# A change to a kernel

A Trainium2 kernel in raw Bass. Each change is traced through the code before it is run; then its result is given, and at the end why.

## The inputs

From the reference program:

~~~python
D_MODEL = 1024
BATCH = 1
SEQ = 1024
DEPTH = 1
DEC_BATCH = 8
DEC_SEQ = 4
PAST_LEN = 1024
PAGE_SIZE = 128
HEAD_DIM = 128
HEADS_PER_GROUP = 4
GROUP_WINDOWS = (128, 512, 2048)
GROUP_DILATIONS = (1, 4, 16)
N_GROUPS = 3
N_HEADS_A = N_GROUPS * HEADS_PER_GROUP
ATT_WIDTH = N_HEADS_A * HEAD_DIM
MERGE_WIDTH = HEADS_PER_GROUP * HEAD_DIM
ATT_SCALE = HEAD_DIM ** -0.5
LRU_WIDTH = D_MODEL
LRU_BLOCKS = 16
LRU_BLOCK = LRU_WIDTH // LRU_BLOCKS
CONV_WIDTH = 4
RG_C = 8.0
D_FF = 4 * D_MODEL
PLE_DIM = 256
REL_BUCKETS = 32
REL_MAX_DIST = 2048
NORM_EPS = 1e-6
NEG_INF = -1e30
SPLITS = (ATT_WIDTH, 2 * ATT_WIDTH, 3 * ATT_WIDTH, 3 * ATT_WIDTH + LRU_WIDTH,
          3 * ATT_WIDTH + 2 * LRU_WIDTH, 3 * ATT_WIDTH + 2 * LRU_WIDTH + D_MODEL)
IN_WIDTH = 3 * ATT_WIDTH + 2 * LRU_WIDTH + 2 * D_MODEL
kernel_name = 'dilated_swa_rglru_hybrid_step'
~~~

The reference program's inputs, by name, type and shape:

~~~text
x_prompt: float32 [1, 1024, 1024]
x_sample: float32 [8, 4, 1024]
p_prompt: float32 [1, 1, 1024, 256]
p_sample: float32 [1, 8, 4, 256]
cache_kv1: float32 [1, 8, 128, 2, 4, 128]
cache_kv2: float32 [1, 8, 512, 2, 4, 128]
cache_kv3: float32 [1, 8, 1024, 2, 4, 128]
state_conv: float32 [1, 8, 3, 1024]
state_lru: float32 [1, 8, 1024]
rel_bias: float32 [32, 12]
g_mix: float32 [1, 1024]
w_in: float32 [1, 1024, 8704]
g_q: float32 [1, 128]
g_k: float32 [1, 128]
w_oa: float32 [1, 512, 1024]
w_conv: float32 [1, 4, 1024]
b_conv: float32 [1, 1024]
w_rg_a: float32 [1, 16, 64, 64]
b_rg_a: float32 [1, 1024]
w_rg_i: float32 [1, 16, 64, 64]
b_rg_i: float32 [1, 1024]
lam: float32 [1, 1024]
w_ob: float32 [1, 1024, 1024]
w_o: float32 [1, 1024, 1024]
g_mlp: float32 [1, 1024]
w_up: float32 [1, 1024, 4096]
w_down: float32 [1, 4096, 1024]
g_ple: float32 [1, 1024]
w_ple_gate: float32 [1, 1024, 1024]
w_ple_in: float32 [1, 256, 1024]
~~~

## The kernel

This version passes the check below. Parts that the changes do not touch are left out, as marked.

~~~python
import math
from contextlib import ExitStack
import numpy as np
import concourse.bass as bass
from concourse import mybir
ALU = mybir.AluOpType
ACT = mybir.ActivationFunctionType
F32 = mybir.dt.float32
F32R = mybir.dt.float32r
AX_X = mybir.AxisListType.X
P = 128
D = 1024
KD = D // P
# ... lines 14 to 16 left out
T = NP_ + NS
NCH = 3
CH = T // NCH
HD = 128
HG = 4
# ... lines 22 to 33 left out
TOEP = 384
# ... lines 35 to 38 left out
TH = T // 2
QT = TH // 2
NPAIR = 16
NBLK = 8
NDP = 4
NU = NPAIR + NBLK * NDP
NPIECE = 7 * NU
OPERAND = {1: 0, 2: 1, 3: 2, 5: 3, 6: 4, 7: 5, 4: 6}
HORDER = ((0, 1), (1, 2), (4, 6), (5, 7), (3, 5), (2, 3), (6, 4))
STAGES = (0, 1, 2, 0, 1, 2, 0, 1, 2, 0, 1, 2, 0, 2, 1, 2)
NQ = 3 * HG * NG + KD
# ... lines 50 to 84 left out
def build(nc, a):
    with ExitStack() as ctx:
# ... lines 87 to 103 left out
        X = alloc("x_res", [P, KD, T])
# ... lines 105 to 108 left out
        def vcol(name, k):
            return vec[:, VEC[name] + k:VEC[name] + k + 1]
# ... lines 111 to 114 left out
        x2_dram = nc.dram_tensor("x2_dram", (KD, P, T), F32, kind="Internal").ap()
        hid_dram = nc.dram_tensor("hid_dram", (NBLK, P, 7, 2, TH), F32, kind="Internal").ap()
        att_dram = nc.dram_tensor("att_dram", (HG + 1, P, T), F32, kind="Internal").ap()
        shared.update(
# ... lines 119 to 121 left out
            x2_dram=x2_dram, hid_dram=hid_dram)
# ... lines 123 to 126 left out
            shared["S"][n] = sem("p_" + n)
# ... lines 128 to 158 left out
def prologue(nc, ctx, a, shared):
    sem, ident, ones, vec, clam, c_eps = \
        shared["sem"], shared["ident"], shared["ones"], shared["vec"], shared["clam"], shared["c_eps"]
    act_hi, act_lo, X, vcol, lt = shared["act_hi"], shared["act_lo"], shared["X"], shared["vcol"], shared["lam_tmp"]
# ... lines 163 to 166 left out
    S = shared["S"]
    x_loaded = [S[f"tile{k}_loaded"] for k in range(KD)]
    def placed(name, at, shape, dt=F32):
        return nc.alloc_sbuf_tensor_at(name, shape, dt, offset=at)
# ... lines 171 to 187 left out
    def part(c):
# ... lines 189 to 191 left out
    def sync(sp):
# ... lines 193 to 197 left out
        def expand(g):
            for h in range(HG):
                row = bias_dram[g, h]
                src = bass.AP(row.tensor, row.offset, [[0, P], [1, TOEP]])
# ... lines 202 to 235 left out
        for at, fill in ((shared["m_all"], 0.0), (shared["s_all"], 1.0), (shared["L"], 0.0)):
# ... lines 237 to 301 left out
    def vector(dve):
# ... lines 303 to 344 left out
        def chain(ins):
            n[0] += 1
            ins.then_inc(S["lam_v"], 1)
            dve.wait_ge(S["lam_v"], n[0])
# ... lines 349 to 354 left out
        for odd in (13, 11, 9, 7, 5, 3, 1):
# ... lines 356 to 402 left out
def attention(nc, ctx, a, shared):
# ... lines 404 to 406 left out
    NSTEP = HG * NG
    LAST = NSTEP + 2
    w_raw, w_hi, w_lo = shared["ring"]
    X, R = shared["X"], shared["R"]
# ... lines 411 to 413 left out
    lo_at = shared["cursor"][0]
# ... lines 415 to 418 left out
    hi_at = shared["cursor"][0]
# ... lines 420 to 447 left out
    S = shared["S"]
# ... lines 449 to 453 left out
        S[n] = sem("at_" + n)
    def wait(eng, name, n):
        if n > 0:
            eng.wait_ge(S[name], n)
# ... lines 458 to 474 left out
        at = c * CH // R
# ... lines 476 to 509 left out
    def sync(sp):
        def load_w(b):
            wait(sp, "whi", b - 1)
            wait(sp, "wlo", b - 1)
            src = a["w_qkv"][b] if b < 3 * NSTEP else a["w_ga"][b - 3 * NSTEP].rearrange("p (k c) -> p k c", k=KD) if b < NQ else \
# ... lines 515 to 589 left out
    def gpsimd(pool):
        def split_lo(b):
            pool.wait_ge(S["whi"], b + 1)
            nk = KD if b < NQ else HG
            pool.tensor_tensor(w_lo[:, b % 2, 0:nk], w_raw[:, b % 2, 0:nk], w_hi[:, b % 2, 0:nk].bitcast(F32), ALU.subtract).then_inc(S["wlo"], 1)
# ... lines 595 to 598 left out
    def scalar(act):
# ... lines 600 to 698 left out
        def split_head(j):
# ... lines 700 to 706 left out
            src = att_raw[:, j] if j < HG - 1 else o0[j % 2][:]
# ... lines 708 to 712 left out
    def vector(dve):
        def normalise(s, i):
# ... lines 715 to 726 left out
            for dst, at in chunk_places(qkt[s % 2][:, kind], None, g, c):
                ins = dve.scalar_tensor_tensor(out=dst, in0=as_placed(pj[i % 3], at, g), scalar=gqk[:, kind:kind + 1],
# ... lines 729 to 752 left out
        def maxima(s, p):
# ... lines 754 to 766 left out
            for x, u in enumerate(us):
                r, nb = rows(u), keys(g, u)[1]
                if u == TL:
                    nk = NS + CK[g]
                    src, b = pSS[:, 0:nk], bias_s[:, 0:nk]
                else:
                    nk = nb * P
                    src = pS[:, x * 256:x * 256 + nk]
# ... lines 775 to 795 left out
        def over_groups(op, jj, g, done):
            src = e[:, 0] if g == 1 else mx
# ... lines 798 to 815 left out
        def weigh(jj, g):
            dve.wait_ge(S["ex"], jj + 1)
            dst = o_of(jj, g)
            dve.tensor_tensor(dst[:], dst[:], e[:, g], ALU.mult).then_inc(S["prod"], 1)
        def combine(jj, part):
# ... lines 821 to 824 left out
            dst, og = o0[jj % 2], o_of(jj, g)
# ... lines 826 to 830 left out
        def split_head(j):
# ... lines 832 to 834 left out
            src = att_raw[:, j] if j < HG - 1 else o0[j % 2][:]
# ... lines 836 to 1026 left out
class Units:
# ... lines 1028 to 1031 left out
        self.at = {p: n for n, p in enumerate(self.order)}
# ... lines 1033 to 1044 left out
        at = -1
# ... lines 1046 to 1050 left out
    def block(self, r):
        return (r - NPAIR) // NDP
    def hidden_after(self, n):
# ... lines 1054 to 1060 left out
        dp, y = divmod(y, 7)
# ... lines 1062 to 1066 left out
        self.at = {p: n for n, p in enumerate(self.order)}
        self.slot, self.before, count = {}, {}, [0, 0]
# ... lines 1069 to 1074 left out
        self.block, self.sources = {}, []
# ... lines 1076 to 1081 left out
def dense(nc, ctx, a, shared):
    cursor = shared["cursor"]
    alloc, sem, ones, vec, clam, c_eps, vcol = \
        shared["alloc"], shared["sem"], shared["ones"], shared["vec"], shared["clam"], shared["c_eps"], shared["vcol"]
    act_hi, act_lo, att_dram, act_at = shared["act_hi"], shared["act_lo"], shared["att_dram"], shared["act_at"]
    X, (w_raw, w_hi, w_lo) = shared["X"], shared["ring"]
# ... lines 1088 to 1090 left out
    G = [alloc(f"tmp{n}", [P, T]) for n in range(4)]
    b_hi_at = cursor[0]
    b_hi = alloc("b_hi", [P, KD, T], F32R)
    Z = nc.alloc_sbuf_tensor_at("z", [P, KD, T], F32, offset=cursor[0])
    b_lo = alloc("b_lo", [P, KD, T], F32R)
# ... lines 1096 to 1123 left out
    def placed(name, at, shape, dt=F32):
        return nc.alloc_sbuf_tensor_at(name, shape, dt, offset=at)
    tile, half = 4 * T, 4 * 2 * KD * T // 8
    hi_at = {o: b_hi_at + 2 * half * y for y, o in enumerate((0, 1, 4, 5))}
    hi_at.update({o: act_at + 2 * half * y for y, o in enumerate((3, 2, 6))})
    lo_at = {o: at + half for o, at in hi_at.items()}
    spare_at = act_at + 6 * half
    oh = {o: placed(f"op{o}_hi", hi_at[o], [P, 4, TH], F32R) for o in range(7)}
    ol = {o: placed(f"op{o}_lo", lo_at[o], [P, 4, TH], F32R) for o in range(7)}
    ot = {o: placed(f"op{o}_raw", lo_at[o], [P, 4, TH]) for o in (4, 5)}
    stage = [placed(f"hid_stage{y}", at, [P, 8, TH]) for y, at in
             enumerate((spare_at, shared["x_at"], shared["x_at"] + 4 * tile))]
    hraw = placed("hid_raw", spare_at, [P, 4, T])
    ring_at = shared["x_at"] + KD * tile
    up_raw = [placed(f"up_raw{y}", at, [P, 4, 4, P]) for y, at in enumerate((ring_at, g_at))]
    dn_raw = [placed(f"dn_raw{y}", at, [P, 4, 2, P]) for y, at in enumerate((ring_at + 4096, g_at))]
    up_sum = placed("up_sum", g_at + 2 * tile, [P, 2, 4, P])
    dn_sum = placed("dn_sum", g_at + 2 * tile, [P, 2, 2, P])
    up_hi, up_lo = (placed(n, ring_at + at, [P, 4, 4, P], F32R) for n, at in (("up_hi", 8192), ("up_lo", 16384)))
# ... lines 1143 to 1154 stand in the diff
    R = shared["R"]
    NB = NQ + len(R.sources)
    at, slot, before, block, done = R.at, R.slot, R.before, R.block, R.done
    S = shared["S"]
    for n in ("x0_loaded x1_loaded g_loaded "
# ... lines 1160 to 1163 left out
              "ghi glo cv rows xc_hi xc_lo la ex_a th asq qd root_b ix bd h0m h0a h0z scan z save "
              "z_hi z_lo u u_hi u_lo "
              "sqr ssq b_hi b_lo tot tot_s ln rstd "
              "op_hi op_lo whi_p wlo_p strip "
# ... lines 1168 to 1174 stand in the diff
        "e7": ("v_out", 36), "e3": ("rs_done", 72), "hx": ("lns", 4), "hid_hi": ("ln_done", 72),
        "e2": ("max_done", 60), "e5": ("normed", 72), "e4": ("o_ready", 60), "relu": ("p_norm", 60),
        "tsum": ("rcp_done", 60), "hid_lo": ("nmax_done", 60), "op_raw": ("vt_done", 36), "wsum": ("newb", 12),
    }
    S.update({n: S[old] for n, (old, count) in again.items()})
    def since(name, n):
        return S[name], again[name][1] + n if name in again else n
    def wait(eng, name, n):
        if n > 0:
            eng.wait_ge(S[name], n)
    def wait_evicted(eng, name, m):
        p = (name, m)
        eng.wait_ge(S[f"ev{slot[p]}"], before[p] + 1)
# ... lines 1188 to 1194 left out
    def c2(ap):
        return ap.rearrange("p (c t) -> p c t", c=2)
# ... lines 1197 to 1200 left out
    def weights(b):
        if b == block["gt", 0]:
            return gt_hi, gt_lo
        return w_hi[:, b % 2], w_lo[:, b % 2]
    def chain(r, m):
        at = {2: 6, 7: 0, 4: 0}.get(m, 4 - 2 * (r % 2))
        return psum[:, at:at + 2, 0:QT]
# ... lines 1208 to 1211 left out
    def piece(n):
        r, m = U.order[n]
        src = sums(r)[:, m - 5] if m in (5, 6) else raw(r)[:, {1: 0, 2: 1, 7: 2, 4: 3, 3: 1}[m]]
        hi, lo = (up_hi, up_lo) if r < NPAIR else (dn_hi, dn_lo)
        return src, hi[:, U.slot[n]], lo[:, U.slot[n]]
    def staged(r):
# ... lines 1218 to 1223 stand in the diff
        return oh[o][:, at:at + 2], ol[o][:, at:at + 2]
    def k2(ap):
        return ap.rearrange("p (k t) -> p k t", k=2)
    def residual(r, m):
        dp = (r - NPAIR) % NDP
        k, t = {1: (0, 0), 2: (0, 0), 3: (0, 1), 4: (1, 0), 5: (1, 1), 6: (1, 0), 7: (1, 1)}[m]
        return X[:, 2 * dp + k, t * TH:(t + 1) * TH]
# ... lines 1231 to 1233 left out
    def sync(sp):
        def load_w(b):
# ... lines 1236 to 1238 left out
            sp.dma_start(w_raw[:, b % 2, 0:nk], a["w_" + name][m].rearrange("p (k c) -> p k c", k=nk)).then_inc(S[f"w{b % 2}_loaded"], 16)
# ... lines 1240 to 1251 left out
        def store_y(m):
            sp.wait_ge(S["y"], m + 1)
            sp.dma_start(a["y_t"][:, m], X[:, m]).then_inc(S["y_stored"], 16)
        def load_x(m):
            if m < 2:
                wait(sp, "u", KD - 1 + m)
            else:
                sp.wait_ge(*since(f"x2_{m % 2}", 16 * (m // 2)))
                sp.wait_ge(*since("hx", m - 1))
                sp.wait_ge(S["sqr"], m - 1)
            sp.dma_start(G[2 + m % 2][:], a["x_t"][:, m]).then_inc(S[f"x{m % 2}_loaded"], 16)
        def store_x2(m):
            wait_evicted(sp, "wo", m)
            sp.dma_start(x2_dram[m], G[2 + m % 2][:]).then_inc(S[f"x2_{m % 2}"], 16)
        def load_unit(r):
            y = r % 2
            src = a["w_us"][r] if r < NPAIR else a["w_ds"][r - NPAIR]
            if r == 0:
                sp.wait_ge(S["whi"], block["wo", KD - 1] + 1)
                sp.wait_ge(S["wlo"], block["wo", KD - 1] + 1)
            elif r == 1:
                sp.wait_ge(S["ssq"], KD - 1)
            else:
                sp.wait_ge(S["wlo_p"], U.done(r - 2, 4))
            sp.dma_start(raw(r)[:, 0:2], src[:, 0:2]).then_inc(S[f"raw{y}a"], 16)
# ... lines 1277 to 1327 stand in the diff
            sp.wait_ge(S["strip"], NPIECE)
            for k in range(KD):
                sp.dma_start(pe_out[k][:], shared["pe_dram"][k]).then_inc(S[f"tile{k}_loaded"], 16)
        for name, m in R.order:
            if (name, m) == ("gt", 0):
                feed()
            if (name, m) in block and block[name, m] + 2 < NB and (name, m) not in (("wo", KD - 2), ("wo", KD - 1)):
                load_w(block[name, m] + 2)
# ... lines 1336 to 1352 left out
        for c in range(NCH):
            sp.wait_ge(S["y"], KD + c)
            part = slice(c * CH, (c + 1) * CH)
            sp.dma_start(a["y_t"][:, KD - 1, part], X[:, KD - 1, part]).then_inc(S["y_stored"], 16)
# ... lines 1357 to 1361 left out
    def tensor(pe):
        def product(name, m, hi, lo, ready=None, aside=False):
# ... lines 1364 to 1366 left out
            if (name, m) == ("gt", 0):
                for x in (2, 3, 4, 5):
                    pe.wait_ge(*since(f"e{x}", NU))
# ... lines 1370 to 1378 left out
            for k in range(nk):
# ... lines 1380 to 1383 left out
                for w, x in ((whi, lo), (whi, hi), (wlo, hi)):
                    for c in range(NCH):
                        part = slice(c * CH, (c + 1) * CH)
                        at = x[k][:, part] if name == "gt" else x[:, k, part]
# ... lines 1388 to 1394 stand in the diff
        def sample_sums():
            pe.wait_ge(S["ln"], 3)
            pe.matmul(pair[:, 0, 0:NS], ones[:], ssq3[:, NP_:T], start=True, stop=True).then_inc(S["tot_s"], 1)
        def column_quarters():
            pe.wait_ge(S["ssq"], KD)
            pe.wait_ge(*since("e2", 1))
            for q in range(4):
                ins = pe.matmul(psum[:, (2, 3, 6, 7)[q], 0:QT], ones[:], G[1][:, q * QT:(q + 1) * QT], start=True, stop=True)
            ins.then_inc(S["tot"], 1)
        def strip(r, m):
            n = U.at[r, m]
            whi, wlo = piece(n)[1:]
            o, j = OPERAND[m], [k for _, k in HORDER].index(m)
            at = 0 if r < NPAIR else 2 * (U.block(r) % 2)
# ... lines 1409 to 1479 left out
    def scalar(act):
# ... lines 1481 to 1565 left out
        def scaled(m):
            wait_evicted(act, "wo", m)
            act.activation(X[:, m], G[2 + m % 2][:], ACT.Copy, scale=vcol("g_mlp", m)).then_inc(S["hx"], 1)
            act.wait_ge(*since("hx", m + 1))
        def squared(m):
            if m == 0:
                act.wait_ge(S["u"], KD)
            wait(act, "ssq", m)
            dst = G[0] if m < KD - 1 else sq_last
            act.activation(dst[:], G[2 + m % 2][:], ACT.Square).then_inc(S["sqr"], 1)
        def operand_hi(o, k):
            src, need = {0: (X[:, 2 * k, 0:TH], 0), 1: (X[:, 2 * k + 1, 0:TH], 0), 5: (ot[5][:, k], 1), 3: (X[:, 2 * k, TH:T], 2),
                         4: (ot[4][:, k], 3), 2: (X[:, 2 * k + 1, TH:T], 4), 6: (X[:, 2 * k, 0:TH], 4)}[o]
            if need:
                act.wait_ge(*since("op_raw", 4 * k + need))
            if o in (2, 3, 6):
                act.wait_ge(S["mm"], done("wo", KD - 1))
            act.activation(oh[o][:, k], src, ACT.Copy).then_inc(S["op_hi"], 1)
        def piece_hi(n):
            r, m = U.order[n]
            src, hi, lo = piece(n)
            if n < 4:
                act.wait_ge(S["mm"], done("wo", KD - 2 + n // 2))
            else:
                act.wait_ge(S["strip"], U.free[n])
            if m in (1, 2, 4):
                act.wait_ge(*since(f"raw{r % 2}{'b' if m == 4 else 'a'}", 16 * (r // 2 + 1)))
            else:
                act.wait_ge(*since("wsum", 4 * r + {5: 1, 6: 2, 7: 3, 3: 4}[m]))
# ... lines 1595 to 1604 stand in the diff
        def square_hidden(r):
            for x in range(2):
                act.wait_ge(*since("relu", 3 * r + 2 + x))
                h = staged(r)[:, 2 * x:2 * x + 2]
# ... lines 1609 to 1627 stand in the diff
            for h in range(2):
                act.activation(c2(G[3][:, h * TH:(h + 1) * TH]), psum[:, 2 + 4 * h:4 + 4 * h, 0:QT], ACT.Ln, bias=c_eps[:],
                               scale=1.0 / D).then_inc(S["ln"], 1)
            act.wait_ge(S["ln"], 2)
            act.activation(G[3][:], G[3][:], ACT.Exp, scale=-0.5).then_inc(S["rstd"], 1)
        def inverse_rms3():
            act.wait_ge(S["tot"], 2)
            act.activation(c2(rstd3[:, 0:NP_]), pair[:], ACT.Ln, bias=c_eps[:], scale=1.0 / D).then_inc(S["ln"], 1)
            act.wait_ge(S["tot_s"], 1)
            act.activation(rstd3[:, NP_:T], pair[:, 0, 0:NS], ACT.Ln, bias=c_eps[:], scale=1.0 / D).then_inc(S["ln"], 1)
            act.wait_ge(S["ln"], 4)
            act.activation(rstd3[:], rstd3[:], ACT.Exp, scale=-0.5).then_inc(S["rstd"], 1)
        def feed():
            last = KD // 2 - 1
            piece_hi(2)
            piece_hi(3)
# ... lines 1644 to 1650 stand in the diff
                    operand_hi(4, last)
                if (r, m) == (NPAIR, 2):
                    square_hidden(r - 1)
                if n == 1:
# ... lines 1655 to 1661 stand in the diff
                    piece_hi(x)
                if n == 0:
# ... lines 1664 to 1678 stand in the diff
                feed()
            if (name, m) == ("wo", KD - 1):
                nxt += 1
            elif (name, m) in block and nxt < NB:
# ... lines 1683 to 1686 left out
            if name == "ao":
                for k in ((0, 1) if m == 0 else (m + 1,) if m + 1 < KD else ()):
                    act.wait_ge(S["ga_out"], 3 * (k + 1))
                    act.activation(X[:, k], X[:, k], ACT.Sigmoid).then_inc(S["sga"], 1)
# ... lines 1691 to 1735 left out
            elif name == "gt":
# ... lines 1737 to 1745 left out
                        act.activation(g, g, ACT.Sigmoid).then_inc(S["sg"], 1)
    def gpsimd(pool):
        def split_lo(b):
            s, nk = b % 2, R.sources[b - NQ][2]
# ... lines 1750 to 1763 stand in the diff
            pool.tensor_tensor(lo, src, hi.bitcast(F32), ALU.subtract).then_inc(S["wlo_p"], 1)
        def weight_sums(r):
            A, W = raw(r), sums(r)
            for h in "ab":
                pool.wait_ge(*since(f"raw{r % 2}{h}", 16 * (r // 2 + 1)))
            pool.wait_ge(S["wlo_p"], U.done(r - 1, 5))
            pool.wait_ge(*since("wsum", 4 * r))
            pool.tensor_tensor(W[:, 0], A[:, 2], A[:, 3], ALU.add).then_inc(S["wsum"], 1)
            pool.wait_ge(*since("wsum", 4 * r + 1))
            pool.tensor_tensor(W[:, 1], W[:, 0], A[:, 0], ALU.subtract).then_inc(S["wsum"], 1)
            pool.tensor_tensor(A[:, 2], A[:, 0], A[:, 2], ALU.subtract).then_inc(S["wsum"], 1)
        def last_weight_sum(r):
            A, W = raw(r), sums(r)
            pool.wait_ge(S["wlo_p"], U.done(r, 2))
            pool.wait_ge(*since("wsum", 4 * r + 3))
            pool.tensor_tensor(A[:, 1], A[:, 1], W[:, 1], ALU.subtract).then_inc(S["wsum"], 1)
        def feed():
            piece_lo(2)
            piece_lo(3)
            for n, (r, m) in enumerate(U.order):
                for x in U.pieces_after.get(n, ()):
                    piece_lo(x)
                    of, product = U.order[x]
                    if product == 2 and of > NPAIR:
                        last_weight_sum(of)
# ... lines 1789 to 1802 stand in the diff
                feed()
            if (name, m) == ("wo", KD - 1):
                nxt += 1
            elif (name, m) in block and nxt < NB:
                split_lo(nxt)
                nxt += 1
            if (name, m) == ("xb", 0):
                pool.memset(xcat[:, 0:3], 0.0).then_inc(S["init"], 1)
                pool.wait_ge(S["ghi"], 1)
                pool.tensor_tensor(g_lo[:], g_raw[:], g_hi[:].bitcast(F32), ALU.subtract).then_inc(S["glo"], 1)
            elif name == "yb":
                if m:
# ... lines 1815 to 1831 stand in the diff
                       6: (22 + 2 * k, X[:, 2 * k, 0:TH])}[o]
            dve.wait_ge(S["op_hi"], at)
            dve.tensor_tensor(ol[o][:, k], src, oh[o][:, k].bitcast(F32), ALU.subtract).then_inc(S["op_lo"], 1)
        def operand_sums(k):
            b11, b12 = X[:, 2 * k, 0:TH], X[:, 2 * k, TH:T]
            b21, b22 = X[:, 2 * k + 1, 0:TH], X[:, 2 * k + 1, TH:T]
            dve.wait_ge(*since("hx", 2 * k + 2))
            dve.tensor_tensor(ot[5][:, k], b22, b12, ALU.subtract).then_inc(S["op_raw"], 1)
            operand_lo(1, k)
            dve.wait_ge(*since("op_raw", 4 * k + 1))
            dve.tensor_tensor(b12, b12, b11, ALU.subtract).then_inc(S["op_raw"], 1)
            dve.wait_ge(*since("op_raw", 4 * k + 2))
            dve.tensor_tensor(ot[4][:, k], b22, b12, ALU.subtract).then_inc(S["op_raw"], 1)
            dve.wait_ge(*since("op_raw", 4 * k + 3))
            dve.wait_ge(S["op_lo"], 4 * k + 1)
            dve.tensor_tensor(b11, b21, ot[4][:, k], ALU.subtract).then_inc(S["op_raw"], 1)
# ... lines 1848 to 1850 left out
        def weight_sums(r):
# ... lines 1852 to 1854 left out
            if r == 0:
                dve.wait_ge(*since("hx", KD - 1))
                dve.wait_ge(S["sqr"], KD - 1)
                dve.wait_ge(*since("x2_0", 16 * (KD // 2)))
            else:
                dve.wait_ge(S["wlo_p"], U.done(r - 1, 5))
                dve.wait_ge(*since("wsum", 4 * r))
            dve.tensor_tensor(W[:, 0], A[:, 2], A[:, 3], ALU.add).then_inc(S["wsum"], 1)
            dve.wait_ge(*since("wsum", 4 * r + 1))
            dve.tensor_tensor(W[:, 1], W[:, 0], A[:, 0], ALU.subtract).then_inc(S["wsum"], 1)
            dve.tensor_tensor(A[:, 2], A[:, 0], A[:, 2], ALU.subtract).then_inc(S["wsum"], 1)
        def last_weight_sum(r):
            A, W = raw(r), sums(r)
            dve.wait_ge(S["wlo_p"], U.done(r, 2))
            dve.wait_ge(*since("wsum", 4 * r + 3))
            dve.tensor_tensor(A[:, 1], A[:, 1], W[:, 1], ALU.subtract).then_inc(S["wsum"], 1)
        def add_chain(r, m):
            at, prior = {2: (1, 1), 5: (3, 7), 4: (2, 6)}[m]
            dst = c2(staged(r)[:, at])
            dve.wait_ge(*since(f"e{prior}", r + 1))
            dve.wait_ge(S["strip"], U.done(r, m))
            dve.tensor_tensor(dst, dst, chain(r, m), ALU.add).then_inc(S[f"e{m}"], 1)
        def add_residual(r, m):
# ... lines 1878 to 1887 stand in the diff
        def relu_hidden(r):
            h = staged(r)
            dve.wait_ge(S["rstd"], 1)
            dve.wait_ge(*since("e2", r + 1))
            dve.scalar_tensor_tensor(out=h[:, 1], in0=h[:, 1], scalar=0.0, in1=G[3][:, 0:TH], op0=ALU.max, op1=ALU.mult).then_inc(S["relu"], 1)
            dve.wait_ge(*since("e3", r + 1))
            dve.scalar_tensor_tensor(out=h[:, 0], in0=h[:, 0], scalar=0.0, in1=G[3][:, TH:T], op0=ALU.max, op1=ALU.mult).then_inc(S["relu"], 1)
            dve.wait_ge(*since("e4", r + 1))
            dve.wait_ge(*since("e5", r + 1))
            dve.scalar_tensor_tensor(out=h[:, 2:4], in0=h[:, 2:4], scalar=0.0, in1=k2(G[3][:]), op0=ALU.max, op1=ALU.mult).then_inc(S["relu"], 1)
# ... lines 1898 to 1903 stand in the diff
            dve.wait_ge(*since("tsum", 4 * r + 1))
            dve.tensor_tensor(h[:, 5], h[:, 3], h[:, 4], ALU.subtract).then_inc(S["tsum"], 1)
            dve.wait_ge(*since("tsum", 4 * r + 3))
            dve.tensor_tensor(h[:, 7], h[:, 2], h[:, 5], ALU.subtract).then_inc(S["tsum"], 1)
        def hidden_lo(n, j):
# ... lines 1909 to 1920 stand in the diff
                        for k in range(4):
                            operand_lo(3, k)
                        for k in range(4):
                            operand_lo(2, k)
# ... lines 1925 to 1929 left out
                    elif m == 4:
                        relu_hidden(r)
                        last_weight_sum(r + 1)
                elif (r, m) == (NPAIR, 2):
# ... lines 1934 to 1942 stand in the diff
            dve.wait_ge(S[f"tile{m}_loaded"], 48)
            dve.tensor_tensor(g[:], g[:], pe_out[m][:], ALU.mult).then_inc(S["gp"], 1)
            dve.wait_ge(S["gp"], m + 1)
            dve.tensor_tensor(X[:, m], X[:, m], g[:], ALU.add).then_inc(S["y"], 1)
        def finish_last(m):
            g = hidden(m)
            parts = [slice(c * CH, (c + 1) * CH) for c in range(NCH)]
            dve.wait_ge(S["mm"], done("gt", m))
            dve.wait_ge(S[f"tile{m}_loaded"], 48)
            for c in range(NCH):
                dve.tensor_tensor(g[:, parts[c]], ps[slot["gt", m]][:, c, 0:CH], rstd3[:, parts[c]], ALU.mult).then_inc(S["gl"], 1)
            for c in range(NCH):
                dve.wait_ge(S["sg"], m + c + 1)
                dve.tensor_tensor(g[:, parts[c]], g[:, parts[c]], pe_out[m][:, parts[c]], ALU.mult).then_inc(S["gp"], 1)
                dve.wait_ge(S["gp"], m + c + 1)
                dve.tensor_tensor(X[:, m, parts[c]], X[:, m, parts[c]], g[:, parts[c]], ALU.add).then_inc(S["y"], 1)
        def conv(m):
# ... lines 1960 to 1966 left out
            dve.tensor_scalar(seq(xc[:, NP_:T]), xcat_s[:, :, 0:DS], w[:, 0:1], b, ALU.mult, ALU.add).then_inc(S["cv"], 1)
# ... lines 1968 to 2015 left out
        for name, m in R.order:
# ... lines 2017 to 2034 left out
            elif name == "bo":
# ... lines 2036 to 2038 left out
                ins = dve.tensor_tensor(c3(g[:]), c3(g[:]), out3(name, m), ALU.mult)
                evict(ins, name, m)
                wait_evicted(dve, name, m)
                dve.tensor_tensor(X[:, m], X[:, m], g[:], ALU.add).then_inc(S["u"], 1)
# ... lines 2043 to 2049 left out
            elif name == "wo":
                k, g = m // 2, G[2 + m % 2]
# ... lines 2052 to 2054 left out
                dve.wait_ge(S[f"x{m % 2}_loaded"], 16 * (m // 2 + 1))
                dve.wait_ge(S["mm"], done(name, m))
                evict(dve.tensor_tensor(c3(g[:]), c3(g[:]), out3(name, m), ALU.add), name, m)
                if m % 2:
                    operand_sums(k)
                else:
                    operand_lo(0, k)
                if m == KD - 1:
                    feed()
            elif name == "gt":
# ... lines 2065 to 2071 stand in the diff
                    evict(dve.tensor_tensor(c3(g[:]), out3(name, m), c3(rstd3[:]), ALU.mult), name, m)
                if m:
                    finish(m - 1)
        finish_last(KD - 1)
    return dict(sync=sync, gpsimd=gpsimd, scalar=scalar, vector=vector, tensor=tensor)
# ... lines 2077 to 2083 left out
def layout(i):
    out = {"x_t": feature_major(i["x_prompt"], i["x_sample"]), "p_t": feature_major(i["p_prompt"], i["p_sample"])}
    names = ("g_mix", "g_mlp", "g_ple", "b_conv", "b_rg_a", "b_rg_i", "lam", "w_conv")
# ... lines 2087 to 2141 left out
~~~

## The check

Each version is built for the chip and then run in the instruction-level simulator with its race detector on. The run must end, and the outputs must be finite and agree with the reference within bounds. A version can fail by a data race, a semaphore race, a deadlock, NaN or inf, wrong values, a read of memory that it has not written, or a refusal by the build. The simulator fills memory that was never written with NaN and refuses most reads of bytes that still belong to an earlier tile.

## Change 1, to the kernel above

~~~diff
--- before.py
+++ after.py
@@ -1143,12 +1143,14 @@
     dn_hi, dn_lo = (placed(n, ring_at + at, [P, 8, 2, P], F32R) for n, at in (("dn_hi", 8192), ("dn_lo", 16384)))
     gt_hi = placed("gt_hi", g_at + 3 * tile, [P, KD, P], F32R)
     gt_lo = placed("gt_lo", g_at + 4096, [P, KD, P], F32R)
-    h3_hi = [placed(f"h3_hi{k}", hi_at[k] if k < 7 else spare_at, [P, T], F32R) for k in range(KD)]
-    h3_lo = [placed(f"h3_lo{k}", lo_at[k] if k < 7 else spare_at + tile, [P, T], F32R) for k in range(KD)]
+    h3_hi = [placed(f"h3_hi{k}", (hi_at[k] if k < 6 else (spare_at, hi_at[6])[k - 6]), [P, T], F32R) for k in range(KD)]
+    h3_lo = [placed(f"h3_lo{k}", (lo_at[k] if k < 6 else (spare_at + tile, lo_at[6])[k - 6]), [P, T], F32R) for k in range(KD)]
     sq_last = placed("sq_last", spare_at + 2 * tile, [P, T])
-    sq3, ssq3 = placed("sq3", spare_at + 2 * tile, [P, T]), placed("ssq3", spare_at + 3 * tile, [P, T])
+    ssq3 = placed("ssq3", spare_at + 3 * tile, [P, T])
     pe_out = [placed(f"pe_out{k}", (hi_at[k] if k < 7 else lo_at[0]) + tile, [P, T]) for k in range(KD)]
     gate = [placed(f"gate{y}", lo_at[1 + y] + tile, [P, T]) for y in range(2)]
+    sq3_at = (spare_at + 3 * tile, spare_at + 2 * tile, spare_at, spare_at + tile, hi_at[6], spare_at + 2 * tile, lo_at[1] + tile, lo_at[2] + tile)
+    sq3 = [placed(f"sq3_{k}", at, [P, T]) for k, at in enumerate(sq3_at)]
     rstd3 = placed("rstd3", lo_at[3] + tile, [P, T])
     psum, x2_dram, hid_dram = shared["psum"], shared["x2_dram"], shared["hid_dram"]
     U = Units()
@@ -1168,7 +1170,8 @@
               "gl sg gp y").split():
         S[n] = sem("d_" + n)
     again = {
-        "stage0": ("p_loaded", 32), "stage1": ("wp_loaded", 32), "stage2": ("sel_loaded", 32), "hraw0": ("kc0_loaded", 384),
+        "stage0": ("p_loaded", 32), "stage1": ("wp_loaded", 32), "stage2": ("sel_loaded", 32), "stage0b": ("table_stored", 192), "stage1b": ("pe0_stored", 64),
+        "stage2b": ("pe1_stored", 64), "x2_added": ("prod", 12), "hraw0": ("kc0_loaded", 384),
         "hraw1": ("kc1_loaded", 384), "hraw2": ("bias_loaded", 576), "hraw3": ("vec_loaded", 16), "raw0a": ("e_loaded", 192),
         "raw0b": ("vc_loaded", 192), "raw1a": ("lse_stored", 64), "raw1b": ("att_stored", 48), "x2_0": ("bias_stored", 48),
         "x2_1": ("att_loaded", 48), "sq_h": ("sq_done", 72), "e1": ("exp_done", 60), "e6": ("pt_ready", 60),
@@ -1218,6 +1221,10 @@
         return stage[STAGES[r]]
     def stored(r):
         return f"stage{STAGES[r]}", 16 * STAGES[0:r].count(STAGES[r])
+    def wait_stored(eng, r, parts):
+        name, before_it = stored(r)
+        for part in parts:
+            eng.wait_ge(*since(name + part, before_it + 16))
     def operand(n, j):
         o = HORDER[j][0]
         at = 2 * (n % 2)
@@ -1277,51 +1284,50 @@
             if r == 1:
                 sp.wait_ge(S["tot"], 1)
             sp.dma_start(raw(r)[:, 2:4], src[:, 2:4]).then_inc(S[f"raw{y}b"], 16)
-        def store_hidden(r):
+        def store_hidden(r, part):
             name, before_it = stored(r)
-            sp.wait_ge(*since("tsum", 4 * (r + 1)))
-            sp.dma_start(hid_dram[r // 2][:, :, r % 2], staged(r)[:, 1:8]).then_inc(S[name], 16)
+            if part:
+                sp.wait_ge(*since("tsum", 4 * (r + 1)))
+                sp.dma_start(hid_dram[r // 2][:, 3:7, r % 2], staged(r)[:, 4:8]).then_inc(S[name + "b"], 16)
+            else:
+                sp.wait_ge(*since("sq_h", 2 * (r + 1)))
+                sp.dma_start(hid_dram[r // 2][:, 0:3, r % 2], staged(r)[:, 1:4]).then_inc(S[name], 16)
         def load_hidden(n, j):
             c = 7 * n + j
-            for r in (2 * n, 2 * n + 1):
-                name, before_it = stored(r)
-                sp.wait_ge(*since(name, before_it + 16))
-            if c == 0:
-                name, before_it = stored(12)
-                sp.wait_ge(*since(name, before_it + 16))
-            if c > 3:
-                sp.wait_ge(*since("hid_lo", c - 3))
-            sp.dma_start(k2(hraw[:, c % 4]), hid_dram[n][:, HORDER[j][0]]).then_inc(S[f"hraw{c % 4}"], 16)
-        def reload_x(r, tiles_of):
-            name, before_it = stored(r)
-            sp.wait_ge(*since(name, before_it + 16))
-            for m in tiles_of:
-                sp.wait_ge(*since(f"x2_{m % 2}", 16 * (KD // 2)))
-                sp.dma_start(X[:, m], x2_dram[m]).then_inc(S[f"tile{m}_loaded"], 16)
+            for r in (2 * n, 2 * n + 1) + ((12,) if c == 0 else ()):
+                wait_stored(sp, r, ("", "b"))
+            if c > 2:
+                sp.wait_ge(*since("hid_lo", c - 2))
+            sp.dma_start(k2(hraw[:, c % 3]), hid_dram[n][:, HORDER[j][0]]).then_inc(S[f"hraw{c % 3}"], 16)
+        def load_x2(k):
+            sp.wait_ge(*since(f"x2_{k % 2}", 16 * (KD // 2)))
+            if k:
+                sp.wait_ge(*since("x2_added", k))
+            sp.dma_start(hraw[:, 3], x2_dram[k]).then_inc(S[f"tile{k}_loaded"], 16)
         def feed():
             store_x2(KD - 1)
             load_unit(1)
             load_unit(2)
             for n, (r, m) in enumerate(U.order):
+                if m == 5 and 1 <= r < NPAIR:
+                    load_unit(r + 2)
+                elif m == 4 and r >= NPAIR - 1 and r + 3 < NU:
+                    load_unit(r + 3)
+                elif m == 2 and 1 <= r <= NPAIR:
+                    store_hidden(r - 1, 0)
+                elif m == 7 and 1 <= r < NPAIR:
+                    store_hidden(r - 1, 1)
+                    if r == NPAIR - 2:
+                        for j in range(3):
+                            load_hidden(0, j)
+                elif (r, m) == (NPAIR, 5):
+                    store_hidden(NPAIR - 1, 1)
+                elif m == 1 and r > NPAIR and (r - NPAIR) % 2 and (r - NPAIR) // 2 < KD:
+                    load_x2((r - NPAIR) // 2)
                 for b, j in U.hidden_after(n):
-                    c = 7 * b + j + 4
+                    c = 7 * b + j + 3
                     if c < 7 * NBLK:
                         load_hidden(c // 7, c % 7)
-                if m == 7 and 1 <= r < NPAIR:
-                    store_hidden(r - 1)
-                elif m == 5 and 1 <= r < NPAIR:
-                    load_unit(r + 2)
-                    if r == NPAIR - 2:
-                        for j in range(4):
-                            load_hidden(0, j)
-                elif (r, m) == (NPAIR, 1):
-                    reload_x(NPAIR - 2, range(KD // 2))
-                elif m == 4 and r >= NPAIR - 1 and r + 3 < NU:
-                    load_unit(r + 3)
-                elif (r, m) == (NPAIR, 3):
-                    store_hidden(NPAIR - 1)
-                elif (r, m) == (NPAIR + 1, 5):
-                    reload_x(NPAIR - 1, range(KD // 2, KD))
             load_w(block["gt", 0])
             sp.wait_ge(S["wlo_p"], U.done(NU - 2, 4))
             load_w(block["gt", 1])
@@ -1388,7 +1394,7 @@
                         ins = pe.matmul(ps[s][:, c, 0:CH], w[:, k], at, start=k == 0 and x is lo, stop=k == nk - 1 and w is wlo)
             ins.then_inc(S["mm"], 1)
         def column_sums():
-            pe.wait_ge(S["ssq"], 2 * KD)
+            pe.wait_ge(S["ssq"], 2 * KD - 1)
             for c in range(2):
                 ins = pe.matmul(pair[:, c], ones[:], ssq3[:, c * 512:(c + 1) * 512], start=True, stop=True)
             ins.then_inc(S["tot"], 1)
@@ -1595,10 +1601,15 @@
             act.activation(hi, src, ACT.Copy).then_inc(S["whi_p"], 1)
         def copy_chain(r, m):
             act.wait_ge(S["strip"], U.done(r, m))
+            if r >= NPAIR:
+                wait_stored(act, NPAIR - 2 + (r - NPAIR) // 2, ("", "b"))
+                act.activation(c2(residual(r, m)), chain(r, m), ACT.Copy).then_inc(S[f"e{m}"], 1)
+                return
             if m == 1:
                 name, before_it = stored(r)
                 if before_it:
                     act.wait_ge(*since(name, before_it))
+                    act.wait_ge(*since("tsum", 4 * (r - 1)))
                 if r in (1, 2):
                     act.wait_ge(S["op_lo"], 20 + 4 * r)
             act.activation(c2(staged(r)[:, {1: 1, 6: 2, 7: 3, 3: 0}[m]]), chain(r, m), ACT.Copy).then_inc(S[f"e{m}"], 1)
@@ -1609,19 +1620,28 @@
                 act.activation(h, h, ACT.Square).then_inc(S["sq_h"], 1)
         def hidden_hi(n, j):
             c = 7 * n + j
-            act.wait_ge(*since(f"hraw{c % 4}", 16 * (c // 4 + 1)))
+            act.wait_ge(*since(f"hraw{c % 3}", 16 * (c // 3 + 1)))
             act.wait_ge(S["strip"], U.done(NPAIR - 1 if n < 2 else NPAIR + NDP * (n - 1) - 1, HORDER[j][1]))
-            act.activation(operand(n, j)[0], k2(hraw[:, c % 4]), ACT.Copy).then_inc(S["hid_hi"], 1)
-        def gate_rows(r):
+            act.activation(operand(n, j)[0], k2(hraw[:, c % 3]), ACT.Copy).then_inc(S["hid_hi"], 1)
+        def gate_hi(r, x):
+            m = 2 * ((r - NPAIR) % NDP) + x
             act.wait_ge(S["strip"], U.done(NU - NDP - 1, 4))
             act.wait_ge(*since("hid_lo", 7 * NBLK))
-            for x in range(2):
-                m = 2 * ((r - NPAIR) % NDP) + x
-                act.wait_ge(*since("e4" if x else "e2", r + 1))
-                act.wait_ge(*since("e5" if x else "e3", r + 1))
-                act.activation(h3_hi[m][:], X[:, m], ACT.Copy, scale=vcol("g_ple", m)).then_inc(S["b_hi"], 1)
-                wait(act, "ssq", KD + m)
-                act.activation(sq3[:], X[:, m], ACT.Square).then_inc(S["sqr"], 1)
+            act.wait_ge(*since("x2_added", KD))
+            act.wait_ge(*since("e4" if x else "e2", r + 1))
+            act.wait_ge(*since("e5" if x else "e3", r + 1))
+            if m == KD - 2:
+                act.wait_ge(S["ssq"], KD + 2)
+            elif m == KD - 1:
+                act.wait_ge(S["ssq"], KD + 4)
+            act.activation(h3_hi[m][:], X[:, m], ACT.Copy, scale=vcol("g_ple", m)).then_inc(S["b_hi"], 1)
+        def gate_square(r, x):
+            m = 2 * ((r - NPAIR) % NDP) + x
+            if m == 5:
+                act.wait_ge(S["ssq"], KD + 1)
+            elif m >= KD - 2:
+                act.wait_ge(S["strip"], NPIECE)
+            act.activation(sq3[m][:], X[:, m], ACT.Square).then_inc(S["sqr"], 1)
         def inverse_rms():
             act.wait_ge(S["tot"], 1)
             act.wait_ge(*since("x2_1", 16 * (KD // 2)))
@@ -1644,7 +1664,7 @@
             scaled(KD - 1)
             operand_hi(1, last)
             for n, (r, m) in enumerate(U.order):
-                if r < NPAIR and m in (1, 6, 7, 3):
+                if r < NPAIR + NDP and m in (1, 6, 7, 3):
                     copy_chain(r, m)
                 if n == 0:
                     operand_hi(5, last)
@@ -1655,7 +1675,7 @@
                     for k in range(4):
                         operand_hi(3, k)
                 elif n == 2:
-                    for k in range(4):
+                    for k in range(2):
                         operand_hi(2, k)
                         operand_hi(6, k)
                 for x in U.pieces_after.get(n, ()):
@@ -1664,15 +1684,24 @@
                     squared(KD - 1)
                 elif n == 3:
                     inverse_rms()
+                    for k in range(2, 4):
+                        operand_hi(2, k)
+                        operand_hi(6, k)
                 if m == 2 and 1 <= r < NPAIR:
                     square_hidden(r - 1)
                 for b, j in U.hidden_after(n):
                     hidden_hi(b, j)
-                if m == 2 and r > NU - NDP:
-                    gate_rows(r - 1)
-                if (r, m) == (NU - 2, 2):
+                if r > NU - NDP:
+                    if m in (2, 6):
+                        gate_hi(r - 1, (2, 6).index(m))
+                    elif m in (7, 5):
+                        gate_square(r - 1, (7, 5).index(m))
+                if (r, m) == (NU - 1, 2):
                     split_hi(block["gt", 0])
-            gate_rows(NU - 1)
+            for x in range(2):
+                gate_hi(NU - 1, x)
+            for x in range(2):
+                gate_square(NU - 1, x)
         nxt = NQ + 1
         for name, m in R.order:
             if (name, m) == ("gt", 0):
@@ -1750,14 +1779,17 @@
             pool.wait_ge(S["whi"], b + 1)
             whi, wlo = weights(b)
             pool.tensor_tensor(wlo[:, 0:nk], w_raw[:, s, 0:nk], whi[:, 0:nk].bitcast(F32), ALU.subtract).then_inc(S["wlo"], 1)
-        def add_squares(m, r):
-            src, dst = (sq3, ssq3) if r else (G[0] if m < KD - 1 else sq_last, G[1])
-            pool.wait_ge(S["sqr"], KD * r + m + 1)
-            wait(pool, "ssq", KD * r + m)
+        def add_squares(m):
+            pool.wait_ge(S["sqr"], m + 1)
+            wait(pool, "ssq", m)
             if m == 0:
-                pool.tensor_copy(dst[:], src[:]).then_inc(S["ssq"], 1)
-            else:
-                pool.tensor_tensor(dst[:], dst[:], src[:], ALU.add).then_inc(S["ssq"], 1)
+                pool.tensor_copy(G[1][:], G[0][:]).then_inc(S["ssq"], 1)
+            else:
+                pool.tensor_tensor(G[1][:], G[1][:], G[0][:] if m < KD - 1 else sq_last[:], ALU.add).then_inc(S["ssq"], 1)
+        def add_gate_squares(m):
+            pool.wait_ge(S["sqr"], KD + m + 1)
+            pool.wait_ge(S["ssq"], KD + m - 1)
+            pool.tensor_tensor(ssq3[:], ssq3[:], sq3[m][:], ALU.add).then_inc(S["ssq"], 1)
         def piece_lo(n):
             src, hi, lo = piece(n)
             pool.wait_ge(S["whi_p"], n + 1)
@@ -1789,14 +1821,10 @@
                     elif product == 5 and NPAIR <= of < NU - 1:
                         weight_sums(of + 1)
                 if n == 0:
-                    add_squares(KD - 1, 0)
-                if m == 2 and r > NU - NDP:
-                    for x in range(2):
-                        add_squares(2 * ((r - 1 - NPAIR) % NDP) + x, 1)
-                if (r, m) == (NU - 2, 2):
-                    split_lo(block["gt", 0])
-            for x in (KD - 2, KD - 1):
-                add_squares(x, 1)
+                    add_squares(KD - 1)
+            split_lo(block["gt", 0])
+            for x in range(1, 6):
+                add_gate_squares(x)
         nxt = NQ + 1
         for name, m in R.order:
             if (name, m) == ("gt", 0):
@@ -1815,17 +1843,31 @@
                     pool.wait_ge(S["ghi"], m + 1)
                     pool.tensor_tensor(g_lo[:], g_raw[:], g_hi[:].bitcast(F32), ALU.subtract).then_inc(S["glo"], 1)
             elif name == "wo" and m < KD - 1:
-                add_squares(m, 0)
+                add_squares(m)
                 if m == KD - 2:
                     piece_lo(0)
                     piece_lo(1)
     def vector(dve):
-        def gate_rows(r):
-            for x in range(2):
-                m = 2 * ((r - NPAIR) % NDP) + x
-                dve.wait_ge(S["b_hi"], m + 1)
-                dve.scalar_tensor_tensor(out=h3_lo[m][:], in0=X[:, m], scalar=vcol("g_ple", m), in1=h3_hi[m][:].bitcast(F32),
-                                         op0=ALU.mult, op1=ALU.subtract).then_inc(S["b_lo"], 1)
+        def gate_lo(r, x):
+            m = 2 * ((r - NPAIR) % NDP) + x
+            dve.wait_ge(S["b_hi"], m + 1)
+            if m == KD - 2:
+                dve.wait_ge(S["ssq"], KD + 3)
+            dve.scalar_tensor_tensor(out=h3_lo[m][:], in0=X[:, m], scalar=vcol("g_ple", m), in1=h3_hi[m][:].bitcast(F32),
+                                     op0=ALU.mult, op1=ALU.subtract).then_inc(S["b_lo"], 1)
+        def add_gate_squares(m):
+            dve.wait_ge(S["sqr"], KD + m + 1)
+            dve.wait_ge(S["ssq"], KD + m - 1)
+            dve.tensor_tensor(ssq3[:], ssq3[:], sq3[m][:], ALU.add).then_inc(S["ssq"], 1)
+        def add_x2(k, r):
+            dp, odd = divmod(k, 2)
+            last = r - (r - NPAIR - dp) % NDP
+            for m in (5, 6, 7) if odd else (1, 2, 3):
+                dve.wait_ge(*since(f"e{m}", r + 2 if m == 1 and last + NDP == r + 1 else last + 1))
+            if odd:
+                dve.wait_ge(*since("e4", last + 1 if last < r else last + 1 - NDP))
+            dve.wait_ge(S[f"tile{k}_loaded"], 32)
+            dve.tensor_tensor(X[:, k], X[:, k], hraw[:, 3], ALU.add).then_inc(S["x2_added"], 1)
         def operand_lo(o, k):
             at, src = {0: (4 * k + 1, X[:, 2 * k, 0:TH]), 1: (4 * k + 2, X[:, 2 * k + 1, 0:TH]), 5: (4 * k + 3, ot[5][:, k]),
                        4: (4 * k + 4, ot[4][:, k]), 3: (17 + k, X[:, 2 * k, TH:T]), 2: (21 + 2 * k, X[:, 2 * k + 1, TH:T]),
@@ -1878,10 +1920,11 @@
             prior, now = {1: (2, 0), 2: (1, 1), 3: (3, 0), 4: (6, 1), 5: (7, 1), 6: (4, 0), 7: (5, 0)}[m]
             if now:
                 dve.wait_ge(*since(f"e{prior}", r + 1))
-            elif r >= NPAIR + NDP:
+            else:
                 dve.wait_ge(*since(f"e{prior}", r - NDP + 1))
-            else:
-                dve.wait_ge(S[f"tile{2 * (r - NPAIR) + (m in (6, 7))}_loaded"], 32)
+            added = sum(U.at[NPAIR + 1 + 2 * k, 3] < U.at[r, m] for k in range(KD))
+            if added:
+                dve.wait_ge(*since("x2_added", added))
             dst = c2(residual(r, m))
             dve.wait_ge(S["strip"], U.done(r, m))
             dve.tensor_tensor(dst, dst, chain(r, m), ALU.add).then_inc(S[f"e{m}"], 1)
@@ -1898,6 +1941,9 @@
         def hidden_sums(r):
             h = staged(r)
             dve.wait_ge(*since("sq_h", 2 * r + 1))
+            name, before_it = stored(r)
+            if before_it:
+                dve.wait_ge(*since(name + "b", before_it))
             dve.tensor_tensor(h[:, 4], h[:, 0], h[:, 1], ALU.subtract).then_inc(S["tsum"], 1)
             dve.wait_ge(*since("sq_h", 2 * r + 2))
             dve.tensor_tensor(h[:, 6], h[:, 3], h[:, 0], ALU.subtract).then_inc(S["tsum"], 1)
@@ -1909,12 +1955,12 @@
             c = 7 * n + j
             hi, lo = operand(n, j)
             dve.wait_ge(*since("hid_hi", c + 1))
-            dve.tensor_tensor(lo, k2(hraw[:, c % 4]), hi.bitcast(F32), ALU.subtract).then_inc(S["hid_lo"], 1)
+            dve.tensor_tensor(lo, k2(hraw[:, c % 3]), hi.bitcast(F32), ALU.subtract).then_inc(S["hid_lo"], 1)
         def feed():
             for n, (r, m) in enumerate(U.order):
-                if r >= NPAIR:
+                if r >= NPAIR + NDP or r >= NPAIR and m in (2, 5, 4):
                     add_residual(r, m)
-                elif m in (2, 5, 4):
+                elif r < NPAIR and m in (2, 5, 4):
                     add_chain(r, m)
                 if r < NPAIR:
                     if (r, m) == (0, 2):
@@ -1934,9 +1980,14 @@
                     hidden_sums(r - 1)
                 for b, j in U.hidden_after(n):
                     hidden_lo(b, j)
-                if m == 7 and r > NU - NDP:
-                    gate_rows(r - 1)
-            gate_rows(NU - 1)
+                if m == 3 and r > NPAIR and (r - NPAIR) % 2 and (r - NPAIR) // 2 < KD:
+                    add_x2((r - NPAIR) // 2, r)
+                if r > NU - NDP and m in (3, 4):
+                    gate_lo(r - 1, (3, 4).index(m))
+            for x in range(2):
+                gate_lo(NU - 1, x)
+            for x in (KD - 2, KD - 1):
+                add_gate_squares(x)
         def finish(m):
             g = hidden(m)
             dve.wait_ge(S["sg"], m + 1)
@@ -2065,7 +2116,7 @@
                 g = hidden(m)
                 if m == 0:
                     dve.wait_ge(S["rstd"], 2)
-                    dve.wait_ge(S["ssq"], 2 * KD)
+                    dve.wait_ge(S["ssq"], 2 * KD - 1)
                 wait(dve, "y", m - 1)
                 dve.wait_ge(S["mm"], done(name, m))
                 if m < KD - 1:
~~~

### Trace

1. Inventory, in diff order.
 - Placement: `h3_hi/lo[6]` move to `spare_at`, `spare_at + tile`; `h3_hi/lo[7]` move to `hi_at[6]`, `lo_at[6]`. `sq3` becomes eight buffers, and `sq3[0]` shares bytes with `ssq3`.
 - `again`: `stage0b/1b/2b` and `x2_added` reuse finished semaphores. New helper `wait_stored`.
 - sync: hidden stores are split 1:4 and 4:8; `hraw` becomes a ring of 3; `load_x2` uses `hraw[:, 3]`; `reload_x` goes.
 - tensor: `column_sums` waits `ssq` 15.
 - scalar: copies chains into X for r 16 to 19, splits the gate work, moves operands 2 and 6 for k=2,3 after `inverse_rms`, moves `split_hi(gt,0)`.
 - gpsimd: gate squares 1 to 5 after the loop. vector: `gate_lo`, squares 6 and 7, `add_x2`, new waits.

2. Sizes. `half` is 8T bytes, two tiles; each operand owns four tiles (hi 2, lo 2). Down blocks use `at = 2 * (n % 2)`: block 6 the first tile, block 7 the second. `gate_hi` waits `U.done(NU - NDP - 1, 4)`, the end of block 6, so first tiles (`h3_*`, `sq3[4]` at `hi_at[6]`) are free. `sq3[6]` and `sq3[7]` are second tiles and wait `strip >= NPIECE`. `pe_out[6]` is at `hi_at[6] + tile`, disjoint from `sq3[4]`. Closed.

3. Do the square buffers collide with h3? `sq3[2]` = `spare_at` = `h3_hi[6]`: scalar waits `ssq` KD+2. `sq3[3]` = `h3_lo[6]`: vector waits KD+3. `sq3[4]` = `h3_hi[7]`: KD+4. `sq3[5]` = `sq3[1]`: KD+1. Each number is the add that consumed the old buffer. `sq3[6]`, `sq3[7]` are the gate buffers; vector waits `ssq` 15 before its first gate product. Closed.

4. `ssq3` is read by the m=1 add; who wrote it? Square 0 writes those bytes as `sq3_0`. The add waits `sqr >= KD + 2`, so squares 0 and 1 are complete. The bytes were `hraw[:, 3]`, and `gate_hi` waits `x2_added >= KD`. Counts: 8 old, then m=1..5 reach 13; vector m=6 waits 13, m=7 waits 14, final 15. It matches `2 * KD - 1`. Holds.

5. Can the late gpsimd adds hang scalar? At (47,5) `gate_square` m=5 waits KD+1, which needs gpsimd past its loop and past `split_lo(gt,0)`. Eight down slots put the last pieces before that step, and `split_hi(gt,0)` is issued at (47,2). Sync reaches its load after its loop, whose last hidden load depends on earlier work. No cycle in the printed lines.

6. Stage reuse. Unit r writes planes 0..3 from scalar after store a of the earlier owner and `tsum >= 4 * (r - 1)`, covering units through r-2. STAGES gives distance 3, with 13 after 11 and 15 after 13 at distance 2, and 14 after 10. Plane 0 is not stored but its reads are in `tsum`. Planes 4..7 are rewritten in `hidden_sums` after `since(name + "b", before_it)`. Store a waits both squares, store b all four sums. The old code at r=13 already needed store 11 and hence `tsum` 48, so the r-2 demand adds no new cycle shape. Closed.

7. X as residual. Stage 1 is X tiles 0 to 3, stage 2 tiles 4 to 7. Copies at r=16,17 wait unit 14 (stage 1); r=18,19 wait unit 15 (stage 2), both parts. Products 1, 6, 7, 3 write four distinct half tiles first; 2, 4, 5 add after e1, e6, e7. All of X is written before `add_x2`. Store b of 15 is at (16,5), before (18,1). Closed.

8. `add_x2`. k=0 at (17,3): last=16, e1,e2,e3 >= 17. k=4 at (25,3): last=22, 22+4=26=r+1, so e1 >= 27, for (26,1). k=7 at (31,3): last=31, e5..e7 >= 32 and e4 >= 28, since (31,4) follows. Later adds wait `x2_added`. `tile{k}_loaded` goes 16, 32, 48. That (r+1,1) precedes (r,3) is in left-out `Units`; the special case agrees with it.

9. `hraw[:, 3]` against stage 0: sync passed `wait_stored(12)` in `load_hidden` c=0 before any `load_x2`. Ring of 3: c waits `hid_lo >= c - 2`, so item c-3 is consumed. Preload is 3 and later loads are c+3. DMA completion is by full increments of 16, and the Trainium skill (DMA page) makes only the full count mean landed; all these waits use full counts, with one transfer per slot in flight.

10. Two engines increment e1, e3, e6, e7. Could the vector count for r=20 meet a wait meant for scalar r=19? The chain of (19,6) reuses the PSUM pair of (19,1), (21,1) the pair of (19,3), (19,5) that of (19,6), and (19,4) that of (19,7). The TensorE page says matmuls complete in program order, and bank reuse demands those evictions before the strips that allow r=20. The strip waits themselves are left out. No race follows.

11. Does the later `operand_hi(2,k)` for k=2,3 hang? Vector at (0,2) issues `operand_lo(2,k)` for all k and stalls at `op_hi` 25 until scalar passes `inverse_rms`. That needs `tot`, hence `ssq` 8 and e2 >= 1; `add_chain(0,2)` precedes the stall. Scalar's copy of (0,7) needs strips (0,6), (0,7), whose operands come earlier. `piece_hi` of (0,3) waits `wsum` 4; whether `last_weight_sum(0)` is issued before the stall is left out. It decides the only hang suspicion, and no printed line makes it one.

12. Semaphore bases. `prod` 12 equals one per `weigh`, twelve steps; `pe0/pe1_stored` 64 is four tiles each; `table_stored` 192 is twelve stores, with the stores themselves left out. Copies are scalar PSUM to SBUF, the adds SBUF only on gpsimd: legal.

13. Weighing: the riskiest new access is the in-place accumulation into `ssq3` over `hraw[:, 3]`, closed by `act.wait_ge(*since("x2_added", KD))` and the `sqr` wait. The remaining exposure is the startup order in step 11. The forecast is a pass.

Verdict before the run: it passes the check (chance of passing: 73 in 100).

### Result

The version read memory that it had not written, or went out of bounds.

~~~text
RuntimeError: Attempt to read data for sbuf tensor ssq3_169 (id: 126) accessed memory that's potentially conflicting with
  - sq3_0_180 (line 1125, 
~~~

## Trying a fix

The message says that a read of `ssq3_169` touches bytes that belong to `sq3_0_180`; the "line 1125" belongs to the `sq3_0` entry, and the text is cut after it. `sq3_at[0]` is `spare_at + 3 * tile`, the address of `ssq3`, but `sq3` allocates a second tensor there. `gate_square` for m=0 writes through `sq3[0]`. `add_gate_squares(1)` then reads `ssq3[:]` as its accumulator before anything is written through `ssq3`. Step 4 checked bytes and order, which hold, but not the tensor that owns the bytes. The change to the `sq3` list set this off. A repair must make the seed's writer and readers use one tensor; putting `ssq3` itself in the list does so without a copy. The other printed `sq3` buffers are read through the name that wrote them.

~~~diff
--- before.py
+++ after.py
@@ -1151,5 +1151,5 @@
     gate = [placed(f"gate{y}", lo_at[1 + y] + tile, [P, T]) for y in range(2)]
     sq3_at = (spare_at + 3 * tile, spare_at + 2 * tile, spare_at, spare_at + tile, hi_at[6], spare_at + 2 * tile, lo_at[1] + tile, lo_at[2] + tile)
-    sq3 = [placed(f"sq3_{k}", at, [P, T]) for k, at in enumerate(sq3_at)]
+    sq3 = [placed(f"sq3_{k}", at, [P, T]) if k else ssq3 for k, at in enumerate(sq3_at)]
     rstd3 = placed("rstd3", lo_at[3] + tile, [P, T])
     psum, x2_dram, hid_dram = shared["psum"], shared["x2_dram"], shared["hid_dram"]
~~~

Square 0 now writes `ssq3` itself, so the add of square 1 reads bytes that its own tensor holds. Addresses, space and semaphore counts stay as they were; `sqr` 10 still covers both squares and `ssq` still ends at 15. The patch adds no wait, so the risk is a second fault in the gate tail that the refusal hid, such as a count around `h3_hi[6]` or the late adds. The printed counts there agree, so a pass is likelier. Chance of passing: 82 in 100.

The patched version passed the check.

The patched version passed, so the refusal is gone and no second fault showed; it was not run on a chip. The patch only quiets the check: addresses, instructions and waits are the same as before, and only the tensor name for square 0 differs. It gives up nothing of the change. The first add could instead take `sq3[0][:]` as its `in0`. That this add was the refused read is likely; the message names only tensors.

## Why change 1 failed

The rule that decides the case comes from the check's text: the simulator refuses most reads of bytes that still belong to an earlier tile. As the message and the passing patch show, it goes by the tensor that last wrote them. Before the change, `pool.tensor_copy(dst[:], src[:])` filled the accumulator under its own name, from a separate buffer.

By the printed code a chip would read square 0 correctly: same offset, shape and dtype, with `pool.wait_ge(S["sqr"], KD + m + 1)` ordering write before read.

The trace in hindsight. The forecast was wrong at step 4. It asked who wrote the bytes, answered "Square 0 writes those bytes as `sq3_0`", and closed on order and counts. It assumed that the right bytes at the right time suffice. The check's text, together with two separate `placed` calls at `spare_at + 3 * tile`, showed the refusal beforehand. The new `add_gate_squares` starts at 1 with no copy before it.

Step 13 named the right access, the in-place sum into `ssq3`, but weighed it against the older owner `hraw[:, 3]` and let a semaphore wait close it. A wait orders accesses; it does not change ownership. The ordering counts of step 4 (`sqr` KD + 2, final `ssq` 15) stand on recount.

Step 7 overstates one point, without bearing on this failure. "All of X is written before `add_x2`" is too wide, because `add_x2` for k=0 is issued at (17,3) and the copies into X tiles 4 to 7 come at r=18 and 19. What the code gives is that each tile is written before its own `add_x2`. The startup doubt of step 11 did not come true in the patched version, whose order there is the same.

To carry over. Where two tensors are placed over the same bytes, check that each read uses the name of the tensor that last wrote those bytes. A change that removes the copy which first fills an accumulator is one place where this is easily lost. Correct order and equal addresses do not satisfy this simulator.
